# A change to a kernel

A Trainium2 kernel in raw Bass. Each change is traced through the code before it is run; then its result is given, and at the end why.

## The inputs

From the reference program:

~~~python
D_MODEL = 1024
BATCH = 1
SEQ = 256
DEPTH = 2
GRID_W = 64
CTX_LEN = 256
EPS = 1e-6
ROPE_THETA = 10000.0
Q_BLOCK = 128
FOURIER_WIDTH = D_MODEL // 4
FOURIER_GROUPS = 4
FOURIER_GROUP_DIM = FOURIER_WIDTH // FOURIER_GROUPS
DIFF_WIDTH = D_MODEL - FOURIER_WIDTH
DIFF_HEAD_DIM = 64
DIFF_V_DIM = 2 * DIFF_HEAD_DIM
DIFF_HEADS = DIFF_WIDTH // DIFF_V_DIM
IN_WIDTH_EVEN = 3 * DIFF_WIDTH + FOURIER_WIDTH
ATTN_SCALE = DIFF_HEAD_DIM ** -0.5
LAMBDA_STD = 0.1
CONV_WIDTH = 31
D_FF = -(-8 * D_MODEL // (3 * 256)) * 256
N_A_LAYERS = DEPTH // 2
N_B_LAYERS = DEPTH - N_A_LAYERS
D_RNN = D_MODEL
RG_HEADS = 4
RG_BLOCK = D_RNN // RG_HEADS
CONV_W = 4
RG_C = 8.0
HEAD_DIM = 128
N_HEADS = D_MODEL // HEAD_DIM
D_ATT = N_HEADS * HEAD_DIM
MOBA_BLOCK = 256
MOBA_TOPK = 3
Q_CHUNK = 16
NEG_INF = -1e30
_drawn_inputs = setup_inputs
def setup_inputs(seed=0):
    out = dict(first_inputs(seed))
    for name, value in second_inputs(seed + 1).items():
        if name != "x":
            out[name + "_2"] = value
    return out
def setup_inputs(seed=0):
    import zlib
    import numpy as np
    out = dict(_drawn_inputs(seed))
    spreads = {}
    factors = {'ev_lambda_q2': 8.0,
     'od_pw1_b': 8.0,
     'od_dw_b': 6.042,
     'od_ln_g': 3.55,
     'od_ln_b': 7.726,
     'od_pw2_b': 5.187,
     'norm_g_2': 5.685,
     'rg_conv_b_2': 7.574,
     'rg_b_a_2': 8.0,
     'rg_b_x_2': 8.0,
     'kv_norm_g_2': 8.0,
     'kv_mod_b_2': 8.0,
     'final_norm_g_2': 2.795}
    for name, (base, spread) in spreads.items():
        noise = np.random.default_rng([zlib.crc32(name.encode()), seed]).standard_normal(out[name].shape)
        drawn = base * np.exp(spread * noise) if base else spread * noise
        out[name] = jnp.asarray(drawn.astype(out[name].dtype))
    for name, factor in factors.items():
        out[name] = (out[name] * factor).astype(out[name].dtype)
    return out
~~~

## The kernel

This version passes the check below. Parts that the changes do not touch are left out, as marked.

~~~python
from contextlib import ExitStack
import concourse.bass as bass
from concourse import mybir
F32 = mybir.dt.float32
R32 = mybir.dt.float32r
BF16 = mybir.dt.bfloat16
ALU = mybir.AluOpType
ACT = mybir.ActivationFunctionType
AX_X = mybir.AxisListType.X
P = 128
D = 1024
KT = D // P
S = 256
NT = S // P
EPS = 1e-6
D_FF = 2816
DIFF_W = 768
HEADS = DIFF_W // P
KEYS = 2 * S
SUB_SCALE = 1.0 - 0.2
# ... lines 21 to 104 left out
def build(nc, t_in, out):
    with ExitStack() as ctx:
        sems = {}
        def sem(name):
            if name not in sems:
                sems[name] = ctx.enter_context(nc.semaphore(name))
            return sems[name]
        def seen(kind, stage, n):
            return sem(kind), STEPS_BEFORE[kind, stage] + n
# ... lines 114 to 118 left out
        w_hi = [place(f"w_hi{i}", [P, UNIT], (48 + 8 * i) * KB, R32) for i in range(N_SPLIT)]
# ... lines 120 to 123 left out
        xT_hi = place("xT_hi", [P, KT, S], 164 * KB, R32)
        xT_lo = place("xT_lo", [P, KT, S], 172 * KB, R32)
        x = place("x", [P, NT, D], 180 * KB)
        S1 = 188 * KB
        xn = place("xn", [P, NT, D], S1)
# ... lines 129 to 139 left out
        ident = small("ident", [P, P])
# ... lines 141 to 146 left out
        four_g = small("four_g", [P, 2, 2, P])
# ... lines 148 to 152 left out
        a_col = small("a_col", [P, KT])
        b_col = small("b_col", [P, KT])
        ss = small("ss", [P, 12])
        ms = small("ms", [P, 12])
        rstd = small("rstd", [P, 12])
# ... lines 158 to 196 left out
        o_tok = place("o_tok", [P, NT, DIFF_W], S1)
        o_full = place("o_full", [P, HEADS, S], BIG + 40 * KB)
        dft = place("dft", [P, NT, 512], 196 * KB)
        ftT = place("ftT", [P, 2, 512], BIG)
# ... lines 201 to 251 left out
        bank = [ctx.enter_context(nc.psum_tensor(f"bank{i}", [P, 512], F32)) for i in range(8)]
# ... lines 253 to 257 left out
        s_hi, s_lo, s_used = sem("w_hi"), sem("w_lo"), sem("w_used")
# ... lines 259 to 262 left out
        def pc(name, k=0, n=1):
            return pcol[:, COL[name] + k:COL[name] + k + n]
# ... lines 265 to 268 left out
        def _(sp):
# ... lines 270 to 296 left out
            ada = t_in["ada_w"]
# ... lines 298 to 345 left out
            for t in range(NT):
                sp.wait_ge(sem("result"), t + 1)
                sp.dma_start(out[0, t * P:(t + 1) * P, :], xn[:, t, :]).then_inc(sem("stored"), 16)
            sp.wait_ge(sem("stored"), 16 * NT)
        @block.gpsimd
        def _(pool):
# ... lines 352 to 355 left out
            pool.memset(eps_col[:, :], EPS).then_inc(sem("filled"), 1)
            pool.wait_ge(sem("filled"), 3)
            def pow_half(stage, n):
                pool.wait_ge(*seen("ms", stage, 1))
                pool.tensor_tensor(rstd[:, 0:n], ms[:, 0:n], neg_half[:, 0:n], ALU.pow).then_inc(sem("rstd"), 1)
            def pow_heads(part, a, b):
                pool.wait_ge(*seen("ms", "sub", part))
                pool.tensor_tensor(rstd[:, a:b], ms[:, a:b], neg_half[:, a:b], ALU.pow).then_inc(sem("rstd"), 1)
            def pow_tiles(stage):
                for t in range(NT):
                    pool.wait_ge(*seen("ms", stage, t + 1))
                    pool.tensor_tensor(rstd[:, t:t + 1], ms[:, t:t + 1], neg_half[:, t:t + 1], ALU.pow).then_inc(sem("rstd"), 1)
            def load_job(q, w, col, units=range(4), i=None):
                for j in units:
                    a = 4 * q + j
                    if a >= N_ALAND:
                        pool.wait_ge(s_step, at(2 * (a - N_ALAND) + 2, i, 8))
                    pool.dma_start(a_land[j % 2][:, :].rearrange("p (k n) -> p k n", k=2),
                                   kview(w)[:, 2 * j:2 * j + 2, bass.ds(col, D)]).then_inc(a_landed[j % 2], 16)
            def load_bias(q, src):
                for g in range(4):
                    pool.dma_start(row_bias[q][32 * g:32 * g + 32, :],
                                   src[:, 256 * g:256 * g + 256].broadcast_to([32, 256])).then_inc(sem("row_bias_in"), 16)
# ... lines 379 to 392 left out
            def load_gate(name, dst):
                pool.wait_ge(sem("gate_out"), gate_stored("pw2b" if name == "pw2" else name))
                pool.dma_start(dst[:, :], gate_dram[name][0:1, :].broadcast_to([P, D])).then_inc(sem("gate_in"), 16)
            ada_b, mod_b = t_in["ada_b"], t_in["mod_b_2"]
            ada = [t_in["ada_w"][n] for n in range(2)]
# ... lines 398 to 400 left out
            for q in range(3):
                load_job(q, ada[0], (q + 2) * D, range(2))
# ... lines 403 to 405 left out
                load_job(q, ada[0], (q + 2) * D, range(2, 4))
            pool.wait_ge(sem("turn"), 12)
            load_bias(0, ada_b[0:1, 2 * D:3 * D])
            gate_rows(0)
# ... lines 410 to 421 stand in the diff
            load_bias("pw2b", t_in["od_pw2_b"])
            def load_row(name, dst, landed_sem):
                src = t_in[name]
                if len(src.shape) == 1:
                    src = src.rearrange("(a n) -> a n", a=1)
                pool.dma_start(dst[:, :], src[0:1, :].broadcast_to([P, D])).then_inc(sem(landed_sem), 16)
            def zero_ffn():
                pool.memset(zeros[:, :], 0.0).then_inc(sem("zeros"), 1)
            pow_tiles("n_ffn0")
            load_job(4, ada[1], 0, range(2))
            zero_ffn()
            pool.wait_ge(*seen("lo", "sub", HEADS))
            pool.wait_ge(sem("four_y"), 1)
# ... lines 435 to 437 left out
            for h in range(2):
                for c in range(4):
                    pool.dma_start(pw1_bias[:, c, 256 * h:256 * h + 256],
                                   t_in["od_pw1_b"][0:1, D * h + 256 * c:D * h + 256 * c + 256].broadcast_to([P, 256])).then_inc(sem("conv_in"), 16)
# ... lines 442 to 456 left out
            pool.wait_ge(*seen("ss", "n_pw1", 2 * NT))
            pool.dma_start(waves[:, :, :], t_in["k_waves"].rearrange("(t p) n -> p t n", p=P)).then_inc(sem("conv_in"), 16)
            pool.dma_start(back[:, :, :], t_in["k_back"].rearrange("c p n -> p c n")).then_inc(sem("conv_in"), 16)
            pool.wait_ge(*seen("lo", "n_pw1", NT * KT))
# ... lines 461 to 488 left out
            pool.tensor_tensor(rstd[:, 4:4 + NT], ms[:, 4:4 + NT], neg_half[:, 0:NT], ALU.pow).then_inc(sem("rstd"), 1)
# ... lines 490 to 512 left out
        def _(act):
            def split_hi(u, i=None):
# ... lines 515 to 518 left out
                if u >= N_SPLIT:
                    act.wait_ge(s_used, at(u - N_SPLIT + 1, i, 6))
                act.activation(w_hi[u % N_SPLIT][:, :], w_land[n % N_LAND][:, :], ACT.Copy).then_inc(s_hi, 1)
            def job_copy(q, i=None):
# ... lines 523 to 527 left out
                elif q == 3:
                    act.wait_ge(sem("gate_out"), gate_stored("out"))
                src = JOB_ROWS.get(q, COLS)
                if i is not None:
                    act.activation(kept_rows[:, bass.ds(i * 256, 256)], COLS[:, 256:512], ACT.Copy).then_inc(sem("rows_kept"), 1)
                act.activation(job_rows[:, :], src[:, 256:512], ACT.Copy).then_inc(s_rows, 1)
            def norm_square(stage, src, junk):
                for t in range(NT):
                    act.activation(junk[:, t, :], src[:, t, :], ACT.Square,
                                   accum_out=ss[:, t:t + 1]).then_inc(sem("ss"), 1)
            def half_squares(stage, residual_steps, ns=range(2 * NT), tiles_first=False):
                for n in ns:
                    t, c = (n // 2, n % 2) if tiles_first else (n % 2, n // 2)
                    act.wait_ge(sem("xres"), residual_steps + n + 1)
                    if n >= 2:
                        act.wait_ge(*seen("ss", stage, n - 1))
                    if n >= 2 and stage == "n_rg":
# ... lines 545 to 553 stand in the diff
                act.wait_ge(landed[n % N_LAND], 32 * (n // N_LAND + 1))
                act.wait_ge(s_used, u - N_SPLIT + 1)
                for h, done in ((0, sem("w_hi_half")), (1, s_hi)):
                    cols = slice(UNIT // 2 * h, UNIT // 2 * h + UNIT // 2)
                    act.activation(w_hi[u % N_SPLIT][:, cols], w_land[n % N_LAND][:, cols], ACT.Copy).then_inc(done, 1)
            def tile_hi(stage, full, hi, shift, banks, unit, residual_steps=None):
                def upper(t, k):
                    cols = slice(t * P, t * P + P)
                    act.wait_ge(*seen("tr", stage, KT * t + 8))
                    act.activation(full[:, k, cols], bank[banks[t][1]][:, P * (k - 4):P * (k - 4) + P], ACT.Identity,
                                   scale=a_col[:, k:k + 1], bias=mc(shift, k, 1)).then_inc(sem("act_full"), 1)
                for t in range(NT):
# ... lines 566 to 568 left out
                    for k in range(KT):
                        if (t, k) == (0, 4) and residual_steps is not None:
                            half_squares(stage, residual_steps, (3,))
                        act.wait_ge(*(seen("full", stage, 4 * t + k + 1) if k < 4 else seen("act_full", stage, 4 * t + k - 3)))
                        act.activation(hi[:, k, cols], full[:, k, cols], ACT.Copy).then_inc(sem("hi"), 1)
# ... lines 574 to 584 left out
            def load_rows(g):
                r = 0
                for name, n in ROW_GROUPS[g]:
                    if name in ("mod_b_2_0", "mod_b_2_1"):
                        layer = int(name[-1])
# ... lines 590 to 595 left out
            act.dma_start(ident[:, :], t_in["k_ident"]).then_inc(sem("ident_in"), 16)
# ... lines 597 to 612 left out
            for n, name in enumerate(("ev_lambda_q1", "ev_lambda_k1", "ev_lambda_q2", "ev_lambda_k2")):
                act.dma_start(lam_in[:, n, :], t_in[name][0:1, :].broadcast_to([P, 64])).then_inc(sem("consts_in"), 16)
# ... lines 615 to 629 left out
            def turns(c):
# ... lines 631 to 637 left out
            for c in range(5):
# ... lines 639 to 644 left out
                if c == 0:
                    act.wait_ge(sem("ctx_in"), 16)
                    act.wait_ge(*seen("rstd", "n_x", 1))
                    norm_square("n_ctx", ctx_x, ctx_junk)
                if c == 1:
                    act.wait_ge(sem("four_gmm"), 1)
                    act.activation(four_g[:, :, :, :].rearrange("p c f n -> p (c f n)"), bank[2][:, :], ACT.Copy).then_inc(sem("four_gs"), 1)
# ... lines 652 to 654 left out
                if c == 1:
                    act.wait_ge(*seen("lo", "n_ctx", KT))
# ... lines 657 to 662 left out
                if c == 2:
                    act.wait_ge(s_used, 6)
                    for t in range(NT):
                        act.activation(k_ctx[:, t, :], bank[2 + t][:, :], ACT.Copy).then_inc(sem("in_act"), 1)
                if c == 3:
                    act.wait_ge(s_used, 8)
# ... lines 669 to 672 left out
            ITS = [(h, t) for h in range(HEADS) for t in range(NT)]
            def exps(n):
                for c in range(2):
# ... lines 676 to 678 left out
                    act.activation(prob[:, n % 2, c, :], bank[2 * (n % 2) + c][:, :], ACT.Exp, scale=0.125,
                                   bias=nb[:, n % 2, c:c + 1], accum_out=esum[:, n % 2, c:c + 1]).then_inc(sem("d_exp"), 1)
            def head_out(n):
                h, t = ITS[n]
                act.wait_ge(sem("d_pv"), n + 1)
                o = o_tok[:, t, h * P:h * P + P]
                act.activation(o, bank[o_bank(n)][:, 0:P], ACT.Copy, scale=rsum[:, n % 2, 0:1]).then_inc(sem("d_o"), 1)
                if n >= 2:
                    act.wait_ge(*seen("ss", "sub", n - 1))
                act.wait_ge(sem("d_o"), n + 1)
                act.activation(sq_junk[:, n % 2, :], o, ACT.Square,
                               accum_out=ss[:, n:n + 1]).then_inc(sem("ss"), 1)
            def spectrum_rows(f):
                act.wait_ge(sem("four_ft"), f + 1)
                act.activation(ftT[:, f, :], bank[f][:, :], ACT.Copy).then_inc(sem("four_fts"), 1)
            def late_values(src):
                act.wait_ge(*((s_used, 10) if src == 0 else (sem("in_ctx"), 1)))
                for t in range(NT):
                    act.activation(v_tok[:, (NT if src == 0 else 0) + t, 256:768], bank[6 + t][:, :], ACT.Copy).then_inc(sem("in_act"), 1)
            act.wait_ge(sem("in_ctx"), 1)
            exps(0)
            late_values(1)
# ... lines 701 to 721 stand in the diff
            def dense_out(stage, after, residual_steps):
                split_hi(BASE[stage] + 2)
                split_hi(BASE[stage] + 3)
                split_hi(BASE[stage] + 4)
                half_squares(after, residual_steps, (0, 1, 2))
# ... lines 727 to 730 left out
            dense_out("out", "n_ffn0", 0)
# ... lines 732 to 735 left out
            def ffn(layer, loops, first_job):
                base = BASE[f"ffn{layer}"]
                off = layer * FCH
                tile_hi(f"n_ffn{layer}", xfull, xT_hi, 6 * layer + 3, AFTER_DENSE, base + 2, 8 * layer)
                def silu(c, u, i=None):
                    act.wait_ge(s_used, at(u + 2, i, 6))
# ... lines 742 to 793 left out
            for n in range(NT * KT):
                k, cols = n % KT, slice(n // KT * P, n // KT * P + P)
                act.wait_ge(sem("ln_norm"), n + 1)
                act.activation(xfull[:, k, cols], csq[:, k, cols], ACT.Silu, scale=pc("od_ln_g", k),
                               bias=pc("od_ln_b", k)).then_inc(sem("full"), 1)
                act.wait_ge(*seen("full", "ln", n + 1))
                act.activation(xT_hi[:, k, cols], xfull[:, k, cols], ACT.Copy).then_inc(sem("hi"), 1)
# ... lines 801 to 804 left out
            def rg_rows(c):
                act.wait_ge(s_used, base + 2 * c + 2)
# ... lines 807 to 862 left out
            act.wait_ge(s_used, base + 7)
# ... lines 864 to 867 left out
            for k in range(4, KT):
                act.wait_ge(*seen("full", "rg", k + 1))
                act.activation(xT_hi[:, k, :], y_full[:, k, :], ACT.Copy).then_inc(sem("hi"), 1)
            dense_out("rg_out", "n_kv", 16)
            tile_hi("n_kv", kv_full, xT_hi, V_KV, AFTER_DENSE, BASE["kv"] + 2, 16)
            def copies(stage, c, dst):
# ... lines 874 to 878 left out
                act.wait_ge(s_used, BASE[stage] + 2 * c + 2)
# ... lines 880 to 910 left out
            def gate_rows(c):
                act.wait_ge(s_used, base + 2 * c + 2)
# ... lines 913 to 935 left out
            for c in range(2):
                for t in range(NT):
                    part = ag[:, t, 512 * c:512 * c + 512]
                    act.activation(part, part, ACT.Silu).then_inc(sem("ag_silu"), 1)
            for k in range(KT):
                act.wait_ge(*seen("tr", "ao", 4 * (k // 2) + 4))
                act.activation(xT_hi[:, k, :], bank[4 + k // 2][:, 256 * (k % 2):256 * (k % 2) + 256], ACT.Copy).then_inc(sem("hi"), 1)
                act.wait_ge(*seen("lo", "ao", k + 1))
            dense_out("att_out", "n_last", 20)
        @block.vector
        def _(dve):
            count = [0]
            def link(ins):
                count[0] += 1
                ins.then_inc(sem("dve_chain"), 1)
                dve.wait_ge(sem("dve_chain"), count[0])
# ... lines 952 to 958 left out
            def job_units(q, units, i=None, es=range(2)):
                c = 0 if JOBS[q] < V_MOD0 else 2
                for j in units:
                    dve.wait_ge(a_landed[j % 2], at(16 * (2 * q + j // 2 + 1), i, 32))
                    for e in es:
                        n = 2 * j + e
                        w = a_land[j % 2][:, e * D:e * D + D]
                        if n == 0:
                            if q >= 1:
                                dve.wait_ge(s_sums, at(q, i, 1))
                            ins = dve.tensor_scalar(job_sum[:, :], w, silu_c[:, c, n:n + 1], None, ALU.mult)
                        else:
                            dve.wait_ge(s_step, at(8 * q + n, i, 8))
                            ins = dve.scalar_tensor_tensor(out=job_sum[:, :], in0=w, scalar=silu_c[:, c, n:n + 1],
                                                           in1=job_sum[:, :], op0=ALU.mult, op1=ALU.add)
                        ins.then_inc(s_step, 1)
            def job_cols(q, i=None):
                v = JOBS[q]
                dve.wait_ge(*((s_sums, q + 1) if q < 3 else (s_red, at(turned_upto(q), i, 1))))
                if i is None:
# ... lines 979 to 988 left out
            def norm_stats(stage, src, dst, n=NT, width=D):
                dve.wait_ge(*seen("ss", stage, n))
                dve.tensor_scalar(ms[:, 0:n], ss[:, 0:n], 1.0 / width, EPS, ALU.mult, ALU.add).then_inc(sem("ms"), 1)
                dve.wait_ge(*seen("rstd", stage, 1))
                if dst is not None:
                    for t in range(NT):
# ... lines 995 to 1005 stand in the diff
                    if not whole and k % 2 == 0:
                        dve.wait_ge(*seen("tr", stage, 2 * k + 4))
                    src = banks[k // 2][:, 256 * (k % 2):256 * (k % 2) + 256]
                    if b is None:
                        ins = dve.tensor_scalar(full[:, k, :], src, a(k), None, ALU.mult)
                    else:
                        ins = dve.tensor_scalar(full[:, k, :], src, a(k), b(k), ALU.mult, ALU.add)
                    ins.then_inc(sem("full"), 1)
                    if n >= 1:
                        low(n - 1)
                low(len(ks) - 1)
            parts_done = [0]
            def residual(c, t, b, wait):
                cols = slice(512 * c, 512 * c + 512)
                part = tmp[:, parts_done[0] % 2, :]
                parts_done[0] += 1
                dve.wait_ge(*wait)
                link(dve.tensor_tensor(part, bank[b][:, :], gate[:, cols], ALU.mult))
                dve.tensor_tensor(x[:, t, cols], x[:, t, cols], part, ALU.add).then_inc(sem("xres"), 1)
            def tile_mean(stage, t, squares):
                dve.wait_ge(*seen("ss", stage, squares))
                mean_sq = ms[:, t:t + 1]
                if stage == "n_rg":
# ... lines 1029 to 1037 left out
                    dve.scalar_tensor_tensor(out=mean_sq, in0=ms[:, 4 + t:5 + t], scalar=EPS, in1=ss[:, 9 + 2 * t:10 + 2 * t],
                                             op0=ALU.mult, op1=ALU.add).then_inc(sem("ms"), 1)
                else:
                    link(dve.tensor_tensor(mean_sq, ss[:, 2 * t:2 * t + 1], ss[:, 2 * t + 1:2 * t + 2], ALU.add))
                    dve.tensor_scalar(mean_sq, mean_sq, 1.0 / D, EPS, ALU.mult, ALU.add).then_inc(sem("ms"), 1)
            def tile_normed(stage, t):
                dve.wait_ge(*seen("rstd", stage, t + 1))
                dve.tensor_scalar(xn[:, t, :], x[:, t, :], rstd[:, t:t + 1], None, ALU.mult).then_inc(sem("xn"), 1)
# ... lines 1046 to 1053 left out
            def tile_operand(stage, full, hi, lo, shift, banks, between, unit, squares=2 * NT):
                def low(n):
                    t, k = n // KT, n % KT
                    cols = slice(t * P, t * P + P)
                    dve.wait_ge(*seen("hi", stage, n + 1))
                    dve.tensor_tensor(lo[:, k, cols], full[:, k, cols], hi[:, k, cols].bitcast(F32),
                                      ALU.subtract).then_inc(sem("lo"), 1)
                for n in range(NT * KT):
# ... lines 1062 to 1071 left out
                    if k < 4:
                        if k == 0:
                            dve.wait_ge(*seen("tr", stage, n + 4))
                        dve.tensor_scalar(full[:, k, t * P:t * P + P], bank[banks[t][0]][:, P * k:P * k + P],
                                          a_col[:, k:k + 1], mc(shift, k, 1), ALU.mult, ALU.add).then_inc(sem("full"), 1)
# ... lines 1077 to 1134 left out
            ITS = [(h, t) for h in range(HEADS) for t in range(NT)]
            def row_max(n):
                b = n % 2
                if n >= 2:
                    dve.wait_ge(sem("d_exp"), 2 * (n - 1))
# ... lines 1140 to 1158 left out
            plan = [((s_used, 2), 0, 512, 0), ((s_used, 4), 2, 256, 2), ((sem("in_lat"), 1), 0, 512, 4),
# ... lines 1160 to 1179 left out
            full_lo("n_ctx", ctx_full, ctxT_hi, ctxT_lo, bank[4:8], lambda k: b_col[:, k:k + 1],
                    lambda k: mcol_ctx[:, k:k + 1], whole=True)
            split_lo(5)
            take(1)
            job_units(0, range(1))
            split_lo(6)
            take(2)
            job_units(0, (1,))
            split_lo(7)
            job_units(0, (2,))
            split_lo(8)
            job_units(0, (3,))
            job_units(1, (0,))
            softplus_lambda()
            take(3)
            job_units(1, (1,))
            split_lo(9)
# ... lines 1197 to 1202 stand in the diff
                    row_max(n + 1)
                if n == 0:
                    job_units(2, (0, 1))
                dve.wait_ge(sem("d_exp"), 2 * n + 2)
                if n >= 2:
                    dve.wait_ge(sem("d_o"), n - 1)
                link(dve.reciprocal(rsum[:, b, :], esum[:, b, :]))
                link(dve.tensor_scalar(rsum[:, b, 1:2], rsum[:, b, 1:2], esum[:, b, 0:1], lam_tmp[:, 5:6], ALU.mult, ALU.mult))
# ... lines 1211 to 1213 left out
                                         in1=prob[:, b, 0, :], op0=ALU.mult, op1=ALU.add).then_inc(sem("d_diff"), 1)
                if n == 0:
                    split_lo(10)
                if n in (1, 2):
# ... lines 1218 to 1240 stand in the diff
                                  xT_hi[:, HEADS + f, :].bitcast(F32), ALU.subtract).then_inc(sem("four_lo"), 1)
# ... lines 1242 to 1249 stand in the diff
                    dve.wait_ge(sem("x_bias"), 2 * NT)
                residual(0, 0, 0, seen("part", stage, 1))
                residual(0, 1, 1, (s_used, BASE[stage] + 2))
                split_lo(BASE[stage] + 4)
                residual(1, 0, 2, seen("part", stage, 2))
# ... lines 1255 to 1260 left out
                return [(1, 1, 3, (s_used, BASE[stage] + 4))]
            mod_cols(pc("ffn_norm_g", 0, KT), 4)
            left = dense_residual("out", "n_ffn0")
            def ffn(layer, loops, first_job, left):
                base = BASE[f"ffn{layer}"]
                off = layer * FCH
                tile_operand(f"n_ffn{layer}", xfull, xT_hi, xT_lo, 6 * layer + 3, AFTER_DENSE, left, base + 2)
                def hidden(c, i=None):
                    for t in range(NT):
                        dve.wait_ge(sem("silu_g"), at(2 * (off + c) + t + 1, i, 4))
                        dve.tensor_tensor(hid[:, t, :], silu_g[:, t, :], bank[t][:, 256:512], ALU.mult).then_inc(sem("hid"), 1)
                def hidden_lo(c, i=None):
                    dve.wait_ge(sem("hT_hi"), at(off + c + 1, i, 2))
                    dve.tensor_tensor(hT_lo[:, :, :].rearrange("p k s -> p (k s)"), bank[6][:, :],
# ... lines 1275 to 1282 stand in the diff
                def pair(done, q, i, following=True):
                    for b in range(2):
                        u = base + 2 + 6 * done + 3 * b
                        c = 1 + 2 * done + b
                        split_lo(u + 2, i)
                        split_lo(u + 3, i)
                        hidden(c, i)
                        if b == 1 - layer:
                            split_lo(u + 4, i)
                            if following:
                                job_units(q + 1, (0,), i)
                            hidden_lo(c, i)
                            job_cols(q, i)
                            if following:
                                job_units(q + 1, (1,), i)
                        else:
                            job_units(q + layer, (2,), i)
# ... lines 1300 to 1333 left out
            def glu(c):
                dve.wait_ge(s_used, BASE["pw1"] + 2 * c + 2)
# ... lines 1336 to 1417 left out
            def ln_low(n):
                k, cols = n % KT, slice(n // KT * P, n // KT * P + P)
                dve.wait_ge(*seen("hi", "ln", n + 1))
                dve.tensor_tensor(xT_lo[:, k, cols], xfull[:, k, cols], xT_hi[:, k, cols].bitcast(F32),
                                  ALU.subtract).then_inc(sem("lo"), 1)
# ... lines 1423 to 1436 left out
            dve.tensor_scalar(half_bias[:, :], pc("rg_b_x_2", 0, KT), 0.5, None, ALU.mult).then_inc(sem("half_bias"), 1)
# ... lines 1438 to 1482 left out
                                  ALU.subtract).then_inc(sem("lo"), 1)
# ... lines 1484 to 1495 left out
                    dve.tensor_tensor(y_full[:, k, :], uc[:, k, :], gT[:, k, :], ALU.mult).then_inc(sem("full"), 1)
# ... lines 1497 to 1559 left out
            for k in range(KT):
                dve.wait_ge(*seen("hi", "ao", k + 1))
                dve.tensor_tensor(xT_lo[:, k, :], bank[4 + k // 2][:, 256 * (k % 2):256 * (k % 2) + 256],
                                  xT_hi[:, k, :].bitcast(F32), ALU.subtract).then_inc(sem("lo"), 1)
# ... lines 1564 to 1567 left out
            for t in range(NT):
                if t == 1:
                    tile_normed("n_last", 1)
                dve.wait_ge(*seen("xn", "n_last", t + 1))
                dve.tensor_tensor(xn[:, t, :], xn[:, t, :], last_gate[:, :], ALU.mult).then_inc(sem("result"), 1)
        @block.tensor
        def _(pe):
# ... lines 1575 to 1578 left out
            def unit_wait(u, i=None):
                pe.wait_ge(s_lo, at(u + 1, i, 6))
            def half(u, j, hi, lo, banks, last=None, ready=None, ts=range(NT), ks=range(4), part=False):
                wh = w_hi[u % N_SPLIT][:, :].rearrange("p (k n) -> p k n", k=4)
                wl = w_lo[u % N_SPLIT][:, :].rearrange("p (k n) -> p k n", k=4)
                for t in ts:
                    for k in ks:
                        if ready is not None and ADDS[ready]["lo"] == NT * KT:
                            pe.wait_ge(*seen("lo", ready, KT * t + 4 * j + k + 1))
                        elif ready is not None and t == 0:
                            pe.wait_ge(*seen("lo", ready, min(4 * j + k + 1, ADDS[ready]["lo"])))
                        kt = 4 * j + k
                        ins = three(banks[t][:, :], hi[:, kt, t * P:t * P + P], lo[:, kt, t * P:t * P + P],
                                    wh[:, k, :], wl[:, k, :], kt == 0, kt == KT - 1)
                    if part and j == 1 and t == 0:
                        ins.then_inc(sem("part"), 1)
                if last is not None:
                    ins.then_inc(last, 1)
                return ins
            def turn_norm(stage, src, banks):
                pe.wait_ge(*seen("xn", stage, NT))
                for k in range(KT):
                    for t in range(NT):
                        pe.transpose(banks[k // 2][:, 256 * (k % 2) + t * P:256 * (k % 2) + t * P + P],
                                     src[:, t, k * P:k * P + P], ident[:, :]).then_inc(sem("tr"), 1)
            def turn_tile(stage, t, banks):
                pe.wait_ge(*seen("xn", stage, t + 1))
                for k in range(KT):
                    pe.transpose(bank[banks[t][k // 4]][:, P * (k % 4):P * (k % 4) + P],
                                 xn[:, t, k * P:k * P + P], ident[:, :]).then_inc(sem("tr"), 1)
            def first_chunk(stage, u, banks, turned=False):
                if not turned:
                    turn_tile(stage, 0, banks)
                for j in range(2):
                    unit_wait(u + j)
# ... lines 1614 to 1617 left out
            def gate_mid(stage):
                def mid():
                    if stage == "rg_out":
                        pe.wait_ge(sem("rg_turned"), 8)
                    if stage == "out":
                        pe.wait_ge(sem("four_lo"), 2)
                return mid
# ... lines 1625 to 1649 left out
            def turn_rows(g, dst):
                pe.wait_ge(sem(f"prow{g}"), 16 * len(ROW_GROUPS[g]))
                n = sum(k for _, k in ROW_GROUPS[g])
                pe.transpose(dst[:, 0:n], prow[0:n, g, :], ident[0:n, 0:n]).then_inc(sem("prow_tr"), 1)
# ... lines 1654 to 1698 left out
            for c in range(4):
                for side, (event, b) in enumerate(events[c]):
                    for name, n in bank_read[event]:
                        pe.wait_ge(sem(name), n)
                    for j in range(2):
                        u = 2 * c + j
                        if side == 0:
                            unit_wait(u)
                        hi, lo = (xT_hi, xT_lo) if side == 0 else (ctxT_hi, ctxT_lo)
                        if c == 2 and side == 1 and j == 0:
                            pe.wait_ge(*seen("lo", "n_ctx", KT))
                        last = s_used if side == len(events[c]) - 1 else None
                        ins = half(u, j, hi, lo, bank[b:b + 2], last, "n_x" if c == 0 else None)
                        if (c, side, j) == (3, 0, 0):
                            job_sums(0)
                    if last is None:
                        ins.then_inc(sem("in_lat"), 1)
                    if c == 1:
                        pe.wait_ge(*seen("full", "n_ctx", KT))
                    if c >= 1 and side == 0:
                        turn_heads(c - 1)
                if c == 0:
# ... lines 1721 to 1724 left out
                        for f in range(2):
                            ins = pe.matmul(bank[2][:, 256 * m + P * f:256 * m + P * f + P], four_c[:, m, :], four_w[:, f, :],
                                            start=True, stop=True)
                    ins.then_inc(sem("four_gmm"), 1)
# ... lines 1729 to 1734 stand in the diff
                if n >= 2:
                    pe.wait_ge(sem("d_exp"), 2 * (n - 1))
                for c in range(2):
                    pe.matmul(bank[2 * b + c][:, :], qT[64 * c:64 * c + 64, h, t * P:t * P + P],
                              kT[64 * c:64 * c + 64, h, :], start=True, stop=True).then_inc(sem("d_s"), 1)
            def turn_diff(n):
# ... lines 1741 to 1743 left out
                elif n == 5:
                    pe.wait_ge(sem("d_o"), 4)
                else:
                    pe.wait_ge(sem("d_diffT"), n if n < 5 else n - 1)
                for k in range(4):
                    ins = pe.transpose(bank[turn_bank(n)][:, k * P:k * P + P], diff[:, n % 2, k * P:k * P + P], ident[:, :])
                ins.then_inc(sem("d_turn"), 1)
            def diff_v(n):
# ... lines 1752 to 1757 left out
                else:
                    pe.wait_ge(sem("d_o"), n if n < 4 else n - 1)
# ... lines 1760 to 1763 left out
            def late_value_products(src, j, ts=range(NT)):
                u = 8 + j
                unit_wait(u)
                hi, lo = (xT_hi, xT_lo) if src == 0 else (ctxT_hi, ctxT_lo)
                return half(u, j, hi, lo, bank[6:8], s_used if src == 0 and 1 in ts else None, None, ts)
            def token_spectra(f):
                if f == 0:
                    pe.wait_ge(sem("dft_in"), 16)
                    pe.wait_ge(sem("f_tok"), 2)
                    pe.wait_ge(sem("d_exp"), 2 * (len(ITS) - 1))
# ... lines 1774 to 1786 left out
            late_value_products(1, 1).then_inc(sem("in_ctx"), 1)
            for n in range(len(ITS)):
                if n + 2 < len(ITS):
                    scores(n + 2)
# ... lines 1791 to 1796 stand in the diff
                    diff_v(n - 1)
                if n == 0:
                    pe.wait_ge(sem("in_act"), 8)
                if n < 4:
                    late_value_products(0, n // 2, (n % 2,))
                if n == 4:
# ... lines 1803 to 1829 stand in the diff
                            for j in range(2):
                                if t == 0:
                                    unit_wait(u + j)
                                half(u + j, j, xT_hi, xT_lo, banks, s_used if t == 1 else None, ready, (t,), part=True)
                    elif c == 1 and parts and n_chunks == 2:
                        for t in range(NT):
                            for j in range(2):
                                if t == 0:
                                    unit_wait(u + j)
                                last = s_used if t == 1 else None
                                if (t, j) != (1, 1) or norm_after is None:
                                    half(u + j, j, xT_hi, xT_lo, banks, last, None, (t,), part=True)
                                else:
                                    half(u + 1, 1, xT_hi, xT_lo, banks, None, None, (1,), (0, 1))
                                    turn_tile(norm_after, 0, AFTER_DENSE)
                                    half(u + 1, 1, xT_hi, xT_lo, banks, last, None, (1,), (2, 3))
                    else:
                        for j in range(2):
                            unit_wait(u + j)
                            begun = (stage, c, j) == ("rg_out", 0, 0)
                            half(u + j, j, xT_hi, xT_lo, banks, s_used, ready if c == 0 else None, range(begun, NT),
                                 part=parts and n_chunks == 2)
                            if (c, j) == (0, 0) and mid is not None:
                                mid()
                            if within is not None:
                                within(c, j)
                            if (c, j) == job[:2]:
                                job_sums(job[2])
                            if job and (c, j) == (job[0], 1) and job[2] not in GATES:
# ... lines 1859 to 1865 stand in the diff
                def up(c, u, i=None):
                    for j in range(2):
                        unit_wait(u + j, i)
                        half(u + j, j, xT_hi, xT_lo, bank[0:2], s_used)
                def down(c, u, i=None, last=False):
                    unit_wait(u, i)
# ... lines 1872 to 1877 left out
                    for n, (k, h, t) in enumerate(order):
# ... lines 1879 to 1881 left out
                        if last and n in (1, 3, 5):
                            ins.then_inc(sem("part"), 1)
                    ins.then_inc(s_used, 1)
# ... lines 1885 to 1897 left out
                pe.wait_ge(sem("zeros"), layer + 1)
# ... lines 1899 to 1995 left out
            def pw1_after(c):
                if c == 0:
# ... lines 1998 to 2000 left out
                    pe.matmul(bank[7][:, 0:KT], ones[:, :], pc("od_dw_b", 0, KT), start=True, stop=True).then_inc(sem("dw_bias_mm"), 1)
# ... lines 2002 to 2085 left out
                                 xn[:, t, k * P:k * P + P], ident[:, :]).then_inc(sem("tr"), 1)
# ... lines 2087 to 2148 left out
                                 ao[:, t, k * P:k * P + P], ident[:, :]).then_inc(sem("tr"), 1)
# ... lines 2150 to 2152 left out
def constants():
    import numpy as np
    ident = np.eye(P, dtype=np.float32)
# ... lines 2156 to 2204 left out
~~~

## The check

Each version is built for the chip and then run in the instruction-level simulator with its race detector on. The run must end, and the outputs must be finite and agree with the reference within bounds. A version can fail by a data race, a semaphore race, a deadlock, NaN or inf, wrong values, a read of memory that it has not written, or a refusal by the build. The simulator fills memory that was never written with NaN and refuses most reads of bytes that still belong to an earlier tile.

## Change 1, to the kernel above

~~~diff
--- before.py
+++ after.py
@@ -410,12 +410,11 @@
             load_job(3, ada[0], 5 * D, range(2))
             pool.wait_ge(sem("rot"), 16)
             pool.dma_start(mask[:, :], t_in["k_mask"]).then_inc(sem("mask_in"), 16)
-            load_job(3, ada[0], 5 * D, (2,))
-            pow_heads(1, 0, 10)
-            pow_heads(2, 10, 12)
+            load_job(3, ada[0], 5 * D, range(2, 4))
+            pow_heads(1, 0, 8)
+            pow_heads(2, 8, 12)
             pool.wait_ge(sem("four_ft"), 2)
             load_gate("out", gate)
-            load_job(3, ada[0], 5 * D, (3,))
             pool.wait_ge(sem("d_o"), 2 * HEADS)
             load_bias(3, ada_b[0:1, 5 * D:6 * D])
             load_bias(6, ada_b[1:2, 2 * D:3 * D])
@@ -545,9 +544,9 @@
                         act.wait_ge(sem("ss_final"), n - 1)
                     act.activation(sq_half[:, n % 2, :], x[:, t, 512 * c:512 * c + 512], ACT.Square,
                                    accum_out=ss[:, 2 * t + c:2 * t + c + 1]).then_inc(sem("ss"), 1)
-            def full_hi(stage, full, hi, ks=range(KT)):
+            def full_hi(stage, full, hi, ks=range(KT), first=0):
                 for n, k in enumerate(ks):
-                    act.wait_ge(*seen("full", stage, n + 1))
+                    act.wait_ge(*seen("full", stage, first + n + 1))
                     act.activation(hi[:, k, :], full[:, k, :], ACT.Copy).then_inc(sem("hi"), 1)
             def split_halves(u):
                 n = u + ADA0
@@ -701,21 +700,24 @@
             for n in range(len(ITS)):
                 if n + 1 < len(ITS):
                     exps(n + 1)
+                else:
+                    spectrum_rows(0)
+                    spectrum_rows(1)
                 act.wait_ge(sem("d_turn"), n + 1)
                 if n >= 2:
                     act.wait_ge(sem("d_pv"), n - 1)
                 act.activation(diffT[:, n % 2, :, :].rearrange("p k s -> p (k s)"), bank[turn_bank(n)][:, :], ACT.Copy).then_inc(sem("d_diffT"), 1)
                 if n == 11:
-                    spectrum_rows(0)
+                    full_hi("sub", o_full, xT_hi, range(2))
                 if n >= 1:
                     head_out(n - 1)
                 if n == 2:
                     split_hi(11)
                 if n == 3:
                     late_values(0)
+            full_hi("sub", o_full, xT_hi, range(2, 4), 2)
             head_out(len(ITS) - 1)
-            spectrum_rows(1)
-            full_hi("sub", o_full, xT_hi, range(HEADS))
+            full_hi("sub", o_full, xT_hi, range(4, HEADS), 4)
             act.wait_ge(sem("four_y"), 1)
             for f in range(2):
                 act.activation(xT_hi[:, HEADS + f, :], bank[6][:, 256 * f:256 * f + 256], ACT.Copy).then_inc(sem("four_hi"), 1)
@@ -995,11 +997,11 @@
                         dve.tensor_scalar(dst[:, t, :], src[:, t, :], rstd[:, t:t + 1], None, ALU.mult).then_inc(sem("xn"), 1)
             def mod_cols(g, v_scale):
                 link(dve.scalar_tensor_tensor(out=a_col[:, :], in0=mc(v_scale), scalar=1.0, in1=g, op0=ALU.add, op1=ALU.mult))
-            def full_lo(stage, full, hi, lo, banks, a, b, ks=range(KT), turns=2 * KT, whole=False):
+            def full_lo(stage, full, hi, lo, banks, a, b, ks=range(KT), turns=2 * KT, whole=False, first=0):
                 if whole:
                     dve.wait_ge(*seen("tr", stage, turns))
                 def low(n):
-                    dve.wait_ge(*seen("hi", stage, n + 1))
+                    dve.wait_ge(*seen("hi", stage, first + n + 1))
                     dve.tensor_tensor(lo[:, ks[n], :], full[:, ks[n], :], hi[:, ks[n], :].bitcast(F32),
                                       ALU.subtract).then_inc(sem("lo"), 1)
                 for n, k in enumerate(ks):
@@ -1197,6 +1199,16 @@
             job_units(1, (2, 3))
             job_cols(1)
             row_max(0)
+            def heads_mean(h0, h1):
+                a, b = 2 * h0, 2 * h1
+                dve.wait_ge(*seen("ss", "sub", b))
+                dve.tensor_scalar(ms[:, a:b], ss[:, a:b], 1.0 / P, EPS, ALU.mult, ALU.add).then_inc(sem("ms"), 1)
+            def heads_normed(part, h0, h1):
+                dve.wait_ge(*seen("rstd", "sub", part))
+                r = rstd[:, 2 * h0:2 * h1].rearrange("p (h t) -> p t h", t=NT)
+                for t in range(NT):
+                    o = o_tok[:, t, h0 * P:h1 * P].rearrange("p (h e) -> p h e", e=P)
+                    dve.tensor_tensor(o, o, r[:, t, :].unsqueeze(2).broadcast_to([P, h1 - h0, P]), ALU.mult).then_inc(sem("xn"), 1)
             for n, (h, t) in enumerate(ITS):
                 b = n % 2
                 if n + 1 < len(ITS):
@@ -1218,23 +1230,21 @@
                     job_units(2, (n + 1,))
                 if n == 3:
                     split_lo(11)
+                if n == 4:
+                    job_units(3, (0,))
                 if n == 5:
                     job_cols(2)
-                if n >= 10:
-                    job_units(3, (n - 10,))
-            def heads_normed(part, h0, h1):
-                a, b = 2 * h0, 2 * h1
-                dve.wait_ge(*seen("ss", "sub", b))
-                dve.tensor_scalar(ms[:, a:b], ss[:, a:b], 1.0 / P, EPS, ALU.mult, ALU.add).then_inc(sem("ms"), 1)
-                dve.wait_ge(*seen("rstd", "sub", part))
-                r = rstd[:, a:b].rearrange("p (h t) -> p t h", t=NT)
-                for t in range(NT):
-                    o = o_tok[:, t, h0 * P:h1 * P].rearrange("p (h e) -> p h e", e=P)
-                    dve.tensor_tensor(o, o, r[:, t, :].unsqueeze(2).broadcast_to([P, h1 - h0, P]), ALU.mult).then_inc(sem("xn"), 1)
-            heads_normed(1, 0, HEADS - 1)
-            heads_normed(2, HEADS - 1, HEADS)
-            link(dve.tensor_scalar(a_col[:, 0:1], pc("ev_subln_g"), SUB_SCALE, None, ALU.mult))
-            full_lo("sub", o_full, xT_hi, xT_lo, bank[2:5], lambda k: a_col[:, 0:1], None, range(HEADS), 12)
+                if n in (5, 6):
+                    job_units(3, (1,), None, (n - 5,))
+                if n == 9:
+                    heads_mean(0, 4)
+                if n == 10:
+                    heads_normed(1, 0, 4)
+                    link(dve.tensor_scalar(a_col[:, 0:1], pc("ev_subln_g"), SUB_SCALE, None, ALU.mult))
+            full_lo("sub", o_full, xT_hi, xT_lo, bank[2:5], lambda k: a_col[:, 0:1], None, range(4))
+            heads_mean(4, HEADS)
+            heads_normed(2, 4, HEADS)
+            full_lo("sub", o_full, xT_hi, xT_lo, bank[2:5], lambda k: a_col[:, 0:1], None, range(4, HEADS), first=4)
             dve.wait_ge(sem("four_hi"), 2)
             for f in range(2):
                 dve.tensor_tensor(xT_lo[:, HEADS + f, :], bank[6][:, 256 * f:256 * f + 256],
@@ -1242,8 +1252,6 @@
             dve.wait_ge(s_cols, cols_upto(2))
             def dense_residual(stage, after):
                 split_lo(BASE[stage] + 2)
-                if stage == "out":
-                    job_units(3, (2,))
                 split_lo(BASE[stage] + 3)
                 dve.wait_ge(sem("gate_in"), gate_landed(stage))
                 if stage == "pw2":
@@ -1275,8 +1283,10 @@
                                       hT_hi[:, :, :].rearrange("p k s -> p (k s)").bitcast(F32),
                                       ALU.subtract).then_inc(sem("hT_lo"), 1)
                 if layer == 0:
+                    job_units(3, (2,))
+                hidden(0)
+                if layer == 0:
                     job_units(3, (3,))
-                hidden(0)
                 split_lo(base + 3)
                 hidden_lo(0)
                 job_units(first_job, range(2) if layer == 0 else range(2, 4))
@@ -1729,6 +1739,14 @@
                     turn_norm("n_ctx", ctx_x, bank[4:8])
                     pe.wait_ge(sem("four_gs"), 1)
             ITS = [(h, t) for h in range(HEADS) for t in range(NT)]
+            def turn_heads_out(heads):
+                if heads[0] == 0:
+                    pe.wait_ge(sem("d_exp"), 2 * len(ITS))
+                pe.wait_ge(*seen("xn", "sub", NT if heads[0] == 0 else 2 * NT))
+                for h in heads:
+                    for t in range(NT):
+                        pe.transpose(bank[2 + h // 2][:, 256 * (h % 2) + t * P:256 * (h % 2) + t * P + P],
+                                     o_tok[:, t, h * P:h * P + P], ident[:, :]).then_inc(sem("tr"), 1)
             def scores(n):
                 h, t = ITS[n]
                 b = n % 2
@@ -1791,6 +1809,8 @@
                 else:
                     token_spectra(n - 10)
                 turn_diff(n)
+                if n == 11:
+                    turn_heads_out(range(4))
                 if n == 6:
                     pe.wait_ge(s_cols, cols_upto(2))
                 if n >= 1:
@@ -1803,27 +1823,34 @@
                     pe.wait_ge(sem("in_act"), 10)
                     job_reduce(2)
             diff_v(len(ITS) - 1)
-            pe.wait_ge(sem("d_exp"), 2 * len(ITS))
-            for h in range(HEADS):
-                pe.wait_ge(*seen("xn", "sub", NT if h < HEADS - 1 else 2 * NT))
-                for t in range(NT):
-                    pe.transpose(bank[2 + h // 2][:, 256 * (h % 2) + t * P:256 * (h % 2) + t * P + P],
-                                 o_tok[:, t, h * P:h * P + P], ident[:, :]).then_inc(sem("tr"), 1)
-            pe.wait_ge(sem("four_fts"), 2)
-            pe.wait_ge(sem("d_o"), len(ITS) - 1)
-            for f in range(2):
-                for n in range(2):
-                    ins = pe.matmul(bank[6][:, 256 * f:256 * f + 256], four_g[:, n, f, :],
-                                    ftT[:, f, 256 * n:256 * n + 256], start=n == 0, stop=n == 1)
-            ins.then_inc(sem("four_y"), 1)
+            def out_chunk(u, banks):
+                pe.wait_ge(sem("four_fts"), 2)
+                unit_wait(u)
+                half(u, 0, xT_hi, xT_lo, banks, None, "sub", (0,))
+                pe.wait_ge(sem("d_o"), len(ITS) - 1)
+                for f in range(2):
+                    for n in range(2):
+                        ins = pe.matmul(bank[6][:, 256 * f:256 * f + 256], four_g[:, n, f, :],
+                                        ftT[:, f, 256 * n:256 * n + 256], start=n == 0, stop=n == 1)
+                ins.then_inc(sem("four_y"), 1)
+                half(u, 0, xT_hi, xT_lo, banks, None, None, (1,), (0, 1))
+                turn_heads_out(range(4, HEADS))
+                half(u, 0, xT_hi, xT_lo, banks, s_used, None, (1,), (2, 3))
+                unit_wait(u + 1)
+                half(u + 1, 1, xT_hi, xT_lo, banks, s_used, "sub", (0,), (0, 1))
+                pe.wait_ge(sem("four_lo"), 2)
+                half(u + 1, 1, xT_hi, xT_lo, banks, None, None, (0,), (2, 3), part=True)
+                half(u + 1, 1, xT_hi, xT_lo, banks, s_used, None, (1,))
             def dense(stage, n_chunks, ready=None, after=None, before=None, parts=True, job=(), turn_banks=None,
-                      norm_after=None, mid=None, within=None):
+                      norm_after=None, mid=None, within=None, first=None):
                 for c in range(n_chunks):
                     if before is not None:
                         before(c)
                     u = BASE[stage] + 2 * c
                     banks = bank[2 * (c % 2):2 * (c % 2) + 2]
-                    if c == 0 and turn_banks is not None:
+                    if c == 0 and first is not None:
+                        first(u, banks)
+                    elif c == 0 and turn_banks is not None:
                         first_chunk(ready, u, turn_banks, turn_banks == AFTER_DENSE)
                     elif c == 0 and ready == "ln":
                         for t in range(NT):
@@ -1859,7 +1886,7 @@
                                 job_turn(job[2])
                     if after is not None:
                         after(c)
-            dense("out", 2, "sub", mid=gate_mid("out"), norm_after="n_ffn0")
+            dense("out", 2, "sub", first=out_chunk, norm_after="n_ffn0")
             def ffn(layer, loops, first_job):
                 base = BASE[f"ffn{layer}"]
                 off = layer * FCH
~~~

### Trace

1. The diff, hunk by hunk.
 - Pool: job 3 units 2 and 3 load together, and `pow_heads` splits at 8 instead of 10 (`rstd`, `ms`).
 - ACT `full_hi`: gains `first`.
 - ACT loop: both `spectrum_rows` move before the last `d_turn` wait (`ftT`, banks 0 and 1), and `full_hi("sub")` is cut into heads 0-1, 2-3 and 4-5.
 - DVE `full_lo`: gains `first`. `heads_mean` and `heads_normed` are separated, with the first four heads done inside the loop at n = 9 and 10.
 - DVE jobs: job 3 units move to n = 4, 5, 6 and into `ffn`.
 - PE: `turn_heads_out` writes banks 2 to 4 and increments `tr`. `out_chunk` replaces the generic chunk 0 of `dense("out")`, touching banks 0, 1 and 6, `s_used`, `part` and `four_y`.

2. Can the Pool loads block `pow_heads(1, 0, 8)`? The wait is `at(2 * (a - N_ALAND) + 2, i, 8)`. Two `a_land` buffers (index `j % 2`) give a = 14 and 15 the values 26 and 28, taking N_ALAND as 2. DVE ends job 2 at s_step 24. Unit 0 of job 3 at n = 4 gives 26. Unit 1 is taken as e = 0 at n = 5 and e = 1 at n = 6, giving 27 and 28. Both loads are issued before n = 9, when `heads_mean(0, 4)` fires `ms`. The s_sums wait for q = 3 depends on `job_reduce(2)`, whose body is left out. No cycle shows in the printed lines.

3. Does the first normalisation read squares that exist? `heads_mean(0, 4)` waits for ss 8, which is `head_out(7)`, issued by ACT at its n = 8. Pool raises `rstd[:, 0:8]`, and DVE at n = 10 waits for rstd part 1, then scales `o_tok` heads 0-3, giving xn 2. The second part waits for ss 12 and rstd part 2, over columns 8 to 11. Counts agree: two `ms`, two `rstd` and four `xn`, as in the removed form.

4. Can the new interleaving at n = 11 deadlock?
 - PE order: `token_spectra(1)`, `turn_diff(11)`, `turn_heads_out(range(4))`, `diff_v(10)`, `diff_v(11)`.
 - The transposes need d_exp 24 and xn 2. ACT issued `exps(11)` at n = 10, and DVE gave xn 2 at its n = 10.
 - ACT order at n = 11: two spectrum copies, `diffT`, `full_hi` heads 0-1, `head_out(10)`, then heads 2-3 and `head_out(11)`.
 - The heads need `full` 1 to 4 from DVE, which needs `tr` 4 and 8. PE gives those before `diff_v(10)`, which `head_out(10)` awaits.
 - DVE's `low(3)` waits for hi 4, given before `head_out(11)`. Then `heads_mean(4, 6)` waits for ss 12.
 The chain moves forward throughout.

5. Are the banks of the transposes free? Banks 2 and 3 held scores, whose last reads are the exps, covered by d_exp 24. Bank 4 (heads 4, 5) is written after xn 4, which follows ss 12 and hence all `head_out`s. DVE reads with `2 * k + 4`: k = 0, 2, 4 give tr 4, 8, 12, matching two transposes per head. The `first` offset makes hi waits 5 and 6 for heads 4 and 5, and the last two ACT copies wait for full 5 and 6. These close.

6. Are banks 0 and 1 free for `out_chunk`? They held the token spectra, read by `spectrum_rows(f)` from `bank[f]`. `pe.wait_ge(sem("four_fts"), 2)` comes first and closes it. Bank 6 is written after d_o 11. Placement of `o_full` (BIG + 40 KB) against other buffers rests on left-out lines.

7. `half` contraction bounds. kt == 0 starts and kt == 7 stops. Tile 0 runs kt 0-3 under u, then 4-5, then 6-7 under u + 1. Tile 1 runs 0-1, 2-3, then 4-7. Each bank gets one start and one stop. xT rows 6 and 7 come from the Fourier part, guarded by `four_lo` 2. Rows 4 and 5 for tile 0 are guarded by `lo` "sub" 5 and 6, because `min(4 * j + k + 1, ...)` with j = 1 gives those. Tile 1 follows in the same queue. These close.

8. Does `s_used` keep its count? In the old path `half(u + j, j, ..., s_used, ...)` ran for j = 0 and 1, so chunk 0 gave one increment per unit: two in all. Let B = BASE["out"] be the value at entry. In `out_chunk`:
 - `half(u, 0, ..., banks, s_used, None, (1,), (2, 3))`: B + 1, the end of unit u.
 - `half(u + 1, 1, ..., banks, s_used, "sub", (0,), (0, 1))`: B + 2, after only kt 4 and 5 of tile 0.
 - `half(u + 1, 1, ..., None, None, (0,), (2, 3), part=True)`: only `part`.
 - `half(u + 1, 1, ..., banks, s_used, None, (1,))`: B + 3.
 Three increments cover two units. `half` does `if last is not None: ins.then_inc(last, 1)`, so the middle one is real.

9. Who waits on B + 2? DVE in `dense_residual` runs `residual(0, 0, 0, seen("part", stage, 1))` and then `residual(0, 1, 1, (s_used, BASE[stage] + 2))`. The first is met when tile 0 ends. The second should mean that tile 1 is finished in bank 1, but B + 2 was reached before tile 0 was done. PE issues tile 1's kt 4-7 products into `bank[1]` right after the `part` increment. DVE takes two link operations and then reads `bank[1][:, :]` with no remaining ordering against those matmuls. `gate_in` and `split_lo` do not wait on tile 1 either. The Trainium skill says a PE write and a VectorE read in one bank and quadrant at one time is a collision, and that hardware does not arbitrate.

10. Later users inherit the surplus. `split_hi` waits `at(u - N_SPLIT + 1, i, 6)`, so from here each `w_hi` slot can be overwritten one unit early, while PE still reads it. `residual(1, 1, 3, (s_used, BASE + 4))` is met one unit early as well. All waits are `>=`, so the surplus releases waiters rather than blocking them. All increments come from PE in its own order, so no two different producers compete for a wait.

11. Weighing. The reordered normalisation, transposes and job loads close on the printed lines. The surplus `s_used` in the tile 0 partial call is certain on every schedule. It leaves DVE's read of bank 1 unordered with tile 1's matmuls, and weight-slot rewrites unordered with their reads. Wrong values would also follow, but the race detector should object first. The forecast is a data race.

Verdict before the run: it fails with a data race (chance of passing: 3 in 100).

### Result

The version failed with a data race.

~~~text
RaceCondition: Single-core race (core 0)
WRITE(w_hi2_57) without proper synchronization with prior op READ(w_hi2_57) which is PE instruction #698, but this WRITE is only synchronized with PE instructions through #689.
Prior Instruction I-5260 :  PE Matmult out=[dt.float32@bank1_set:[[512, 128], [1, 512]]] in=[dt.float32r@w_hi2_57_set:[[2048, 128], [1, 512]], dt.float32r@xT_lo_65_set+1152:[[2048, 128], [1, 128]]] start_tensor_calc=False stop_tensor_calc=False tile_size=(128, 128) tile_position=(0, 0) 
Current Instruction I-1311 : ACT Activation wait:S[w_used]>=12 out=[dt.float32r@w_hi2_57_set:[[2048, 128], [1, 2048]]] in=[dt.float32@w_land4_53_set:[[2048, 128], [1, 2048]], 0, 1, 0] func=ActivationFunctionType.Copy  update:S[w_hi]++1
~~~

## Trying a fix

Step 8 of the trace found this fault, and step 10 its effect on weight slots. The ACT copy into `w_hi2` passed `w_used` 12 on the surplus `s_used`, while PE instruction #698, a tile 1 product with kt 4 to 7, still reads that slot. Only the tile 0 call over `(0, 1)` must lose its increment.

~~~diff
--- before.py
+++ after.py
@@ -1838,5 +1838,5 @@
                 half(u, 0, xT_hi, xT_lo, banks, s_used, None, (1,), (2, 3))
                 unit_wait(u + 1)
-                half(u + 1, 1, xT_hi, xT_lo, banks, s_used, "sub", (0,), (0, 1))
+                half(u + 1, 1, xT_hi, xT_lo, banks, None, "sub", (0,), (0, 1))
                 pe.wait_ge(sem("four_lo"), 2)
                 half(u + 1, 1, xT_hi, xT_lo, banks, None, None, (0,), (2, 3), part=True)
~~~

Chunk 0 again gives one `s_used` per unit, the second after tile 1's last product, so the slot rewrite and `residual(0, 1, 1, ...)` both wait for the reads and writes they need. `part` still fires once. No later wait can be starved, since the old path gave two increments. The remaining risk is a second fault in left-out lines, such as the placement of `o_full` or the loads of job 3, which the early stop may have hidden. Chance of passing: 84 in 100.

The patched version passed the check.

The pass confirms the cause: chunk 0 of "out" gives two `s_used` increments for two units, and the check found no second fault behind the first. The patch cures the fault without adding a wait. It gives up no part of the change and no intended overlap. No other printed call in `out_chunk` has the same surplus. The patched version was not run on a chip, and no run tested the other hunks alone.

## Why change 1 failed

The rule is the code's own: one `s_used` increment per unit, after that unit's last read. Before the change a single `half` call covered both tiles of a unit and counted on its last product, so the same increment guarded the weight slot and the finished tile 1 in bank 1; `part` guards tile 0 in bank 0. The fault matters on a chip too: the Trainium skill's architecture overview calls unsynchronised concurrent access to the same memory a real hazard.

The trace in hindsight. Step 8 decided it: three increments for two units. Step 10 held the reported pair, the `w_hi` rewrite. Step 9 put first the DVE read of `bank[1]`, a second consequence that the message does not name and no run tested separately; the patched version restores that wait as well.

Step 9 is false in "DVE takes two link operations and then reads `bank[1][:, :]`": one linked multiply and one unlinked add precede it, and the read is itself the second linked operation. Its claim that `split_lo` does not wait on tile 1 rests on left-out lines, as do the body of `job_reduce(2)` in step 2 and the buffer placement in step 6. Step 11's "Wrong values would also follow" was not tested, and whether they do depends on timing: the run stopped at the race. The patched version keeps the reordered normalisation and transposes, and the simulator found no fault in them.

To carry over. When one counted matmul call is split into several, recount the increments per weight unit and check that the counting one follows the unit's last read, because a `>=` wait met early frees its buffer, or hands over its result bank, too soon.
